# A change to a kernel

A Trainium2 kernel in raw Bass. Each change is traced through the code before it is run; then its result is given, and at the end why.

## The inputs

From the reference program:

~~~python
D_MODEL = 1024
BATCH = 1
SEQ = 512
DEPTH = 2
GRID_W = 64
D_MIX = D_MODEL
ATTN_WIDTH = D_MIX // 2
SSD_WIDTH = D_MIX - ATTN_WIDTH
HEAD_DIM = 64
N_Q_HEADS = ATTN_WIDTH // HEAD_DIM
N_KV_HEADS = 2
KV_WIDTH = N_KV_HEADS * HEAD_DIM
Q_BLOCK = 128
ROPE_THETA = 10000.0
ROPE_AXIS_DIM = HEAD_DIM // 2
SSD_HEAD_DIM = 64
SSD_HEADS = SSD_WIDTH // SSD_HEAD_DIM
SSD_GROUPS = 2
D_STATE = 128
D_CONV = 5
CONV_PAD = D_CONV // 2
CHUNK = 128
CONV_CH = SSD_WIDTH + 2 * SSD_GROUPS * D_STATE
DT_MIN = 0.001
DT_MAX = 0.1
D_IN_PROJ = ATTN_WIDTH + 2 * KV_WIDTH + SSD_WIDTH + CONV_CH + 2 * SSD_HEADS
D_FF = -(-8 * D_MODEL // (3 * 256)) * 256
EPS = 1e-6
DEPTH_2 = 1
HG_HEADS = 8
HG_HEAD_DIM = 128
HG_WIDTH = HG_HEADS * HG_HEAD_DIM
HG_CHUNK = 64
LRU_WIDTH = D_MODEL
LRU_HEADS = 8
LRU_HEAD_DIM = LRU_WIDTH // LRU_HEADS
LRU_CONV = 4
LRU_C = 8.0
CONV_WIDTH = D_MODEL
CONV_KERNEL = 31
N_BRANCH = 3
D_FF_2 = 2816
_first_inputs = second_inputs
_narrow_inputs = second_inputs
def setup_inputs(seed=0):
    out = dict(first_inputs(seed))
    for name, value in second_inputs(seed + 1).items():
        if name != "x":
            out[name + "_2"] = value
    return out
def setup_inputs(seed=0):
    import zlib
    import numpy as np
    out = dict(_drawn_inputs(seed))
    spreads = {}
    factors = {'q_norm_w': 8.0,
     'k_norm_w': 8.0,
     'cv_dw_b_2': 3.15,
     'cv_ln_g_2': 5.155,
     'cv_ln_b_2': 5.108}
    for name, (base, spread) in spreads.items():
        noise = np.random.default_rng([zlib.crc32(name.encode()), seed]).standard_normal(out[name].shape)
        drawn = base * np.exp(spread * noise) if base else spread * noise
        out[name] = __import__('jax').numpy.asarray(drawn.astype(out[name].dtype))
    for name, factor in factors.items():
        out[name] = (out[name] * factor).astype(out[name].dtype)
    return out
~~~

## The kernel

This version passes the check below. Parts that the changes do not touch are left out, as marked.

~~~python
import numpy as np
import concourse.bass as bass
from concourse import mybir
F32 = mybir.dt.float32
F32R = mybir.dt.float32r
U8 = mybir.dt.uint8
ALU = mybir.AluOpType
ACT = mybir.ActivationFunctionType
AX = mybir.AxisListType.X
P = 128
T = 512
D = 1024
DT = 8
FT = 22
NH = 8
CH = 4
RAW = 4
SPL = 4
LOOK = 3
SLOT = 1024
# ... lines 21 to 27 stand in the diff
LAST = len(LEVELS) + 2
TAPS = 31
MIX_PART = {"hf": 1024, "hq": 0, "hg": 3072, "ca": 6144, "cb": 7168}
MIX_ORDER = [(what, j + i) for j in range(0, 6, 2) for group in (("hf",), ("hq",), ("hg",), ("ca", "cb")) for i in range(2) for what in group]
MIX_ORDER += [(what, j) for group in (("hf", "hq", "hg"), ("ca", "cb")) for j in (6, 7) for what in group]
IN_ORDER = (4, 0, 10, 11, 12, 13, 14, 15, 1, 2, 3, 16, 17)
# ... lines 34 to 40 left out
ADD_SCALE = (1.0, 1.0, 1.0, 1.0, 0.5, 1.0, 0.5)
AFTER_FFN = {2: 0, 5: 1, 6: 2, 8: 3}
AFTER_NORM = {1: 2, 3: 5, 5: 6, 7: 8}
TOKEN_NORM = (0, 2, 6)
GROUP = {
    **dict.fromkeys(["xT", "bT", "zT", "pT"], "turn"),
# ... lines 47 to 53 stand in the diff
    **dict.fromkeys(["shi", "sq", "hsq", "rsq", "rosq", "csq", "sv"], "square"),
    **dict.fromkeys(["root", "hroot", "rroot", "roroot", "croot"], "rooted"),
    **dict.fromkeys(["hlo", "flo", "ylo", "yls", "sslo", "tlo"], "xlow"),
    **dict.fromkeys(["hhi", "fhi", "yhi", "yhs", "sshi", "thi"], "xhigh"),
}
def plan():
# ... lines 60 to 126 left out
SIGNALS = (
# ... lines 128 to 132 left out
    "dve_macc dve_cacc dve_max dve_merge dve_mul dve_nrm dve_own dve_pick dve_runb pe_run dve_rf dve_rf0 "
    "dve_rcs dve_root5 dve_rope dve_ry dve_scale dve_stadd dve_tap dve_ulo dve_w dve_w45 dve_xbt dve_xc dve_xd dve_xlow dve_xscale "
    "dve_xtd pool_ya dve_yl dve_yv dve_yz dve_zout pe_cums pe_dec pe_gates pe_lp pe_off pe_ones pe_pv pe_qk pe_prod "
    "pe_ro pe_sc pe_half pe_slot pe_st pe_token pe_turn pe_yb pe_yt act_ytc pool_sac pe_far pe_near dve_up dve_tots dve_warm dve_rolo act_dt act_qhigh dve_qlow "
).split()
TIMES = {
# ... lines 139 to 158 left out
    "cvsilu": (("act", 0.71467),), "low": (("dve", 1.23),), "ulo": (("dve", 0.80699),), "scale": (("dve", 1.192),),
    "hlo": (("dve", 0.39186),), "acc": (("dve", 0.38239),), "gs": (("dve", 1.005),), "mul": (("dve", 0.64242),),
# ... lines 161 to 164 left out
    "xc": (("dve", 1.2646),), "w": (("dve", 0.7),), "ya": (("pool", 0.64484),), "goff": (("dve", 1.5),),
    "gyb": (("dve", 2.0358),), "zout": (("dve", 0.35826),), "yz": (("act", 0.58785), ("dve", 0.93762),),
    "max": (("dve", 0.7),), "nrm": (("dve", 0.2),), "prs": (("act", 0.86353),), "yv": (("act", 0.37204), ("dve", 0.46663),),
    "hv": (("dve", 0.39296),), "cu": (("dve", 0.71489),), "rf": (("dve", 0.72479),), "tots": (("dve", 1.8794),),
    "up": (("dve", 0.46316),), "pick": (("dve", 0.38827),), "spread": (("act", 0.61122),), "half": (("act", 1.2432),),
    "ry": (("dve", 1.2117),), "ylo": (("dve", 0.6499),), "tap": (("dve", 0.75),), "xbt": (("dve", 1.6509),),
    "ldecay": (("act", 0.59921),), "lclip": (("dve", 1.8772),), "llog": (("act", 0.33339),), "ldiff": (("dve", 1.5808),),
# ... lines 172 to 178 stand in the diff
DELAY = {"v": 0.38043, "zsilu": 0.77358, "pace1": 0.37491, "pace2": 6.0781, "turned": 0.81963, "sums": 0.30369, "ss": 1.401,
         "hsum": 0.075925, "picked": 0.55886, "lru": 5.6906, "sq": 0.27228, "third": 0.17664, "merged": 0.20081, "until": 0.087442}
MAIN_BANKS = (4, 6, 7)
HANDOVER = 0.17528
LOG_EXP = "natural_log_exp_and_others"
FUNCTIONS = {
    **dict.fromkeys("root hroot hsq rroot dta ex dexp gsq exp small rln dd eb roroot ldecay llog lmult croot".split(), LOG_EXP),
    **dict.fromkeys("silu zsilu xsilu cvsilu qsilu gsilu".split(), "silu"),
    **dict.fromkeys("fk qsig gsig cbsig gact bsig".split(), "sigmoid"),
# ... lines 188 to 194 left out
class Order:
    def __init__(self):
# ... lines 197 to 201 left out
        self.bank, self.after = {}, {}
# ... lines 203 to 206 left out
        self.slot_of, self.final, self.low, self.rhs, self.token = {}, {}, {}, {}, {}
        self.first, self.pair_of, self.product_end, self.products = {}, {}, {}, 0
# ... lines 209 to 212 left out
    def add(self, *step):
        group = GROUP.get(step[0], step[0])
        self.count[group] = self.n[step] = self.count.get(group, 0) + 1
        self.steps.append(step)
        t = self.now
        if FUNCTIONS.get(step[0], self.functions) != self.functions:
            self.functions = FUNCTIONS[step[0]]
            self.engine_end["act"] += 1.28
        for engine, us in TIMES.get(step[0], ()):
            t = self.engine_end[engine] = max(t, self.engine_end[engine]) + us
            if engine == "pe":
                self.now = t
            t += HANDOVER
        self.end[step] = t
        return step
# ... lines 228 to 232 left out
    def free(self, key, *evictions):
# ... lines 234 to 236 left out
        self.bank_end[b] = max(self.end[step] for _, step in evictions)
    def load(self):
        if self.next_load < len(self.slots):
            self.add("load", self.next_load)
            self.next_load += 1
    def advance(self, look=LOOK):
        while self.next_split < min(self.next_slot + look, self.used + SPL, len(self.slots)):
            k = self.next_split
            self.next_split += 1
            self.spawn(self.split(k, self.add("high", k)))
    def split(self, k, high):
        yield from self.until(high)
        self.low[k] = self.add("low", k)
        self.load()
    def slot(self, name, i, r0, c0):
        k = self.next_slot
        self.next_slot += 1
        s = self.slots[k]
        assert s[:3] + (s[4],) == (name, i, r0, c0), (s, name, i, r0, c0)
        self.advance()
        self.run(lambda: k in self.low)
        return k
    def release(self):
        self.used += 1
        self.advance()
# ... lines 262 to 269 left out
    def beat(self):
        while any(c[0] <= self.now for c in self.chains):
# ... lines 272 to 274 left out
    def fill(self, time):
        while self.filler and self.engine_end["dve"] <= time + AHEAD:
# ... lines 277 to 281 left out
    def drain(self):
        while self.filler:
# ... lines 284 to 288 left out
    def run(self, ready=None):
        while self.chains and not (ready and ready()):
# ... lines 291 to 295 left out
    def until(self, *steps):
        while any(self.end.get(s, self.now + 1) > self.now for s in steps):
            yield 0.1
    def added(self, *steps):
        while any(s not in self.n for s in steps):
            yield 0.1
    def room(self, count=1, ring="side"):
        while sum(b not in self.held and self.bank_end[b] <= self.now for b in self.ring[ring]) < count:
            yield 0.1
    def product(self, p, rhs, name, i, c0, rows=((0, DT),)):
# ... lines 306 to 308 left out
        for r0, nr in rows:
            k = self.slot(name, i, r0, c0)
            for r in range(nr):
                self.slot_of[p, r0 + r] = (k, r, nr)
# ... lines 313 to 317 left out
    def product_group(self, rhs, wanted, needs={}):
# ... lines 319 to 322 left out
        for r in range(DT):
            if r in needs:
                self.run(lambda: needs[r] in self.n)
            for p, _, _, _ in wanted:
                self.slot_of[p, r] = (self.final[p], r, DT)
# ... lines 328 to 331 left out
    def product_tokens(self, p, rhs, name, i, c0, rescaled=None):
# ... lines 333 to 335 left out
        for r0 in range(0, DT, 2):
            k = self.slot(name, i, r0, c0)
            self.slot_of[p, r0] = k
# ... lines 339 to 360 left out
    def product_wide(self, p, rhs, name, i, c0, rescaled):
# ... lines 362 to 366 left out
        for r in range(DT):
            k = self.slot(name, i, r, c0)
            self.slot_of[p, r] = k
# ... lines 370 to 379 left out
    def rescale(self, m, p, r0):
        self.run(lambda: ("root", m) in self.n)
        for j in (r0, r0 + 1):
            self.x["scale", m, j] = self.x_now[j]
            self.add("scale", m, j)
        for j in (r0, r0 + 1):
            self.after["hhi", m, j] = (p, j if (p, j) in self.slot_of else r0)
# ... lines 387 to 406 left out
    def mean_square(self, m):
# ... lines 408 to 413 left out
        if m == 5:
            yield DELAY["ss"]
# ... lines 416 to 435 left out
    def ffn(self, f, gate, up, down, i, up0):
        m = NORM_FFN[f]
        for pair in SEVEN:
            at_ = self.slots.index((gate, i, 0, DT, pair * P, P))
            self.pair_of[at_] = self.pair_of[at_ + 1] = (f, pair)
        self.x["sv", f] = list(self.x_now)
        self.advance(SPL)
        self.spawn(self.mean_square(m))
        self.product_group(("U", m), [(("gate", f, 0), gate, i, 0), (("up", f, 0), up, i, up0)])
# ... lines 445 to 447 left out
        for part, rows in zip(PARTS, DOWN):
            for j in part:
                if j + 1 in SEVEN:
                    self.spawn(self.weight_sums(f, j + 1))
                if j in SEVEN:
                    self.seven(f, gate, up, i, up0, j)
                else:
                    self.eight(f, gate, up, i, up0, j)
                self.add("fhi", f, j)
                self.add("flo", f, j)
                if m == 5 and 5 <= j < 5 + DT // 2:
                    self.run(lambda: ("sd", f) in self.n)
# ... lines 460 to 464 left out
            for j in range(DT):
                if part is not PARTS[-1]:
                    self.product(("part", f, j), ("F", f), down, i, j * P, rows)
                    self.x["padd", f, j] = self.x_now[j]
                    self.x_now[j] = self.add("padd", f, j)
# ... lines 470 to 475 left out
    def eight(self, f, gate, up, i, up0, j):
        m = NORM_FFN[f]
        if j > 0:
            self.product(("gate", f, j), ("U", m), gate, i, j * P)
        self.free(("gate", f, j), ("dve_gs", self.add("gs", f, j)))
        self.add("silu", f, j)
        if j > 0:
            self.product(("up", f, j), ("U", m), up, i, up0 + j * P)
        self.free(("up", f, j), ("dve_mul", self.add("mul", f, j)))
    def seven(self, f, gate, up, i, up0, j):
        keys = ("seven", f, j, 0), ("seven", f, j, 1), ("seven", f, j, 2)
        for key in keys:
            self.take(key)
        slots = self.slot(gate, i, 0, j * P), self.slot(up, i, 0, up0 + j * P)
        self.slot_of["seven", f, j] = slots
        self.run(lambda: ("tlo", f, j, 1) in self.n)
# ... lines 492 to 511 left out
        self.add("mul", f, j)
    def combined(self, f):
        yield self.add("sv", f)
        for k in range(4):
            if k < 3:
                done = self.add("ss", f, k)
            else:
                done = self.add("sd", f)
            yield done
            yield self.add("sshi", f, k)
# ... lines 522 to 528 stand in the diff
            yield ("thi", f, j, k)
            self.add("tlo", f, j, k)
    def last_tile(self, f, down, i, j):
        p = ("out", ADD_FFN[f], j)
        self.rhs[p] = ("F", f)
        self.take((*p, 0))
        self.take((*p, 1))
        for r0, nr in DOWN[-1]:
            k = self.slot(down, i, r0, j * P)
            for r in range(nr):
                self.slot_of[p, r0 + r] = (k, r, nr)
# ... lines 540 to 543 left out
        for r in PARTS[-1]:
            _, i, nr = self.slot_of[p, r]
# ... lines 546 to 550 left out
    def last_half(self, h):
        self.add("hadd", h)
        yield self.add("hsq", h)
# ... lines 554 to 556 left out
        yield self.add("hsum", h)
# ... lines 558 to 628 left out
    def attention(self, l):
        yield from self.until(("v", l))
        for u in range(NH // 2 * CH):
# ... lines 632 to 636 left out
            while self.tokens_wait:
# ... lines 638 to 652 left out
    def to_tokens(self, l):
# ... lines 654 to 657 left out
        for i in range(2):
            self.take(("xT", l, i), "side")
            last = self.add("xT", l, i)
        yield last
# ... lines 662 to 751 left out
    def ssd_gate(self, l, c, offs):
        yield from self.until(("zout", l, c - 2) if c >= 2 else ("stadd", l, 2, 1))
        self.add("ya", l, c)
# ... lines 755 to 831 left out
    def recurrences(self, *pair):
# ... lines 833 to 837 left out
        for k in range(len(LEVELS) + 1):
            if k > 0:
                for i in pair:
                    up = self.add("up", i, k)
# ... lines 842 to 845 left out
            for i in pair:
                last = self.add("lp", i, k)
# ... lines 848 to 1123 left out
        for _ in range(2):
# ... lines 1125 to 1131 left out
def build(nc, xkeep, stream, xin, vecs, consts, masks, limits, rope, hbias, gates, out):
# ... lines 1133 to 1175 left out
    WT = sb("WT", 200, [2, T]), sb("WT2", 214, [2, T])
# ... lines 1177 to 1195 left out
    DTR = sb("DTR", 206.25, [CH, 16])
# ... lines 1197 to 1205 left out
    SD = sb("SD", 130, [7, CH, 16])
# ... lines 1207 to 1221 left out
    QB, KB = (QKF[:, i * T:(i + 2) * T].rearrange("p (a b) -> p a b", a=2) for i in (0, 2))
# ... lines 1223 to 1230 left out
    SGA = sb("SGA", 152, [2, T])
# ... lines 1232 to 1254 left out
    S = {name: nc.alloc_semaphore(name) for name in SIGNALS}
# ... lines 1256 to 1260 left out
    s_w = [nc.alloc_semaphore(f"s_w{i}") for i in range(RAW)]
# ... lines 1262 to 1264 left out
    for _, _, _, nr, _, ncol in o.slots:
# ... lines 1266 to 1277 left out
    def slot_tiles(k):
        part = slice(0, o.slots[k][3] * o.slots[k][5])
        return WR[:, k % RAW, part], WHI[:, k % SPL, part], WLO[:, k % SPL, part]
# ... lines 1281 to 1286 left out
    def block_weights(f, j, u):
        k_gate, k_up = o.slot_of["seven", f, j]
# ... lines 1289 to 1330 left out
        def wait_ge(self, sem, value):
            if self.passed.get(id(sem), 0) < value:
                self.passed[id(sem)] = value
                self.engine.wait_ge(sem, value)
    def weights_split(q, k):
        q.wait_ge(S["dve_low"], n[o.low[k]])
    def emptied(q, key):
        for signal, step in o.after[key]:
# ... lines 1339 to 1358 left out
    def tensor_engine(e):
# ... lines 1360 to 1367 left out
        for _ in range(3):
            e.matmul(PS[7][:, :], WARM[:, 0:P], WARM[:, :], start=True, stop=True)
        for step in o.steps:
            kind, *a = step
            if kind == "row":
# ... lines 1373 to 1382 left out
                if right == "H":
                    xhi, xlo = HHI[:, r, :], HLO[:, r, :]
                    q.wait_ge(S["dve_xlow"], n["hlo", of[0], r])
# ... lines 1386 to 1388 left out
                elif right == "split" and of[0] == 3:
                    xhi, xlo = MHI[:, r, :], MLO[:, r, :]
                    q.wait_ge(S["dve_xlow"], n["yls", 3, r])
                elif right == "F":
                    xhi, xlo = FHI[:, r % PART, :], FLO[:, r % PART, :]
                    q.wait_ge(S["dve_xlow"], n["flo", of[0], r])
                else:
# ... lines 1396 to 1400 left out
                    elif right == "heads":
                        q.wait_ge(S["dve_xlow"], n["ylo", r])
                    else:
                        q.wait_ge(S["dve_xlow"], n["yls", of[0], r])
# ... lines 1405 to 1409 left out
            elif kind == "srow":
                f, j, u, r = a
                bank, half, fresh = PRODUCTS[u]
                k_gate, k_up = o.slot_of["seven", f, j]
                out = PS[o.bank["seven", f, j, bank]][:, HALVES[half]]
                if r == 0:
# ... lines 1416 to 1420 left out
                    elif u == 1:
                        q.wait_ge(S["dve_xlow"], n["tlo", f, j, 1])
                        q.wait_ge(S["dve_xlow"], n["sslo", f, 3])
# ... lines 1424 to 1512 left out
            elif kind == "hrow":
# ... lines 1514 to 1521 left out
                q.wait_ge(S["dve_xlow"], n["flo", o.rhs[p][1], r])
# ... lines 1523 to 1529 left out
            elif kind == "hsum":
                h, = a
                q.wait_ge(S["act_square"], n["hsq", h])
# ... lines 1533 to 1640 left out
            elif kind == "qk":
# ... lines 1642 to 1645 left out
                for i in range(2):
                    emptied(q, ("qk", l, 2 * u + i))
                    out, left = PS[o.bank["qk", l, 2 * u + i]][:, :], query(2 * m + i)[:, c * P:(c + 1) * P]
                    e.matmul(out, left, KDS[0][:, m // 2, :], start=True, stop=False)
                    t = e.matmul(out, left, KDS[1][:, m // 2, :], start=False, stop=True)
# ... lines 1651 to 1666 left out
            elif kind == "lp":
                j, k = a
                emptied(q, step)
                left, right = KB[:, j % 2, :], QB[:, j % 2, :]
                if k > 0:
                    q.wait_ge(S["dve_up"], n["up", j, k])
# ... lines 1673 to 1676 left out
                if k < len(LEVELS):
                    for c in range(CH):
                        for b in (0, 64):
                            block = slice(c * P + b, c * P + b + 64)
                            t = e.matmul(out[b:b + 64, 64 * c:64 * c + 64], left[:, block], right[:, block], start=True, stop=True)
                else:
                    for c in range(CH):
                        t = e.matmul(out[64 * (c % 2):64 * (c % 2) + 64, 64 * (c // 2):64 * (c // 2) + 64],
                                     left[:, c * P:c * P + 64], right[:, c * P + 64:(c + 1) * P], start=True, stop=True)
                t.then_inc(S["pe_lp"], 1)
            elif kind == "near":
# ... lines 1688 to 1691 left out
                q.wait_ge(S["dve_up"], n["up", j, LAST - 1])
                e.matmul(PS[o.bank["crossa", j]][:, 0:P], kx[:, 0:P], qx[:, P:2 * P], start=True, stop=True)
                e.matmul(PS[o.bank["crossb", j]][:, 2 * P:3 * P], kx[:, 2 * P:3 * P], qx[:, 3 * P:T], start=True, stop=True).then_inc(S["pe_near"], 1)
            elif kind == "far":
                j, = a
                kx, qx = KB[:, j % 2, :], QB[:, j % 2, :]
                q.wait_ge(S["dve_up"], n["up", j, LAST])
# ... lines 1699 to 1737 left out
    def scalar_engine(e):
        q = Waits(e)
        own = [0]
        def settle(instruction):
            own[0] += 1
            instruction.then_inc(S["act_own"], 1)
            q.wait_ge(S["act_own"], own[0])
        def inverse_root(dst, src, count, eps, signal):
            settle(e.activation(dst, src, ACT.Ln, bias=eps, scale=1.0 / count))
            e.activation(dst, dst, ACT.Exp, scale=-0.5).then_inc(S[signal], 1)
# ... lines 1748 to 1750 left out
        for step in o.steps:
# ... lines 1752 to 1756 left out
            if kind == "high":
                k, = a
                raw, hi, lo = slot_tiles(k)
                q.wait_ge(s_w[k % RAW], 16 * (k // RAW + 1))
                if k >= SPL:
                    q.wait_ge(S["pe_slot"], k - SPL + 1)
                if k in o.pair_of and k - 1 in o.pair_of:
                    hi, raw = hi[:, T:2 * T], raw[:, T:2 * T]
                e.copy(hi, raw).then_inc(S["act_high"], 1)
            elif kind == "sv":
# ... lines 1767 to 1771 left out
                for r in range(4):
                    t = e.activation(SV[:, r, :], X[:, 4 + r, HALVES[1]], ACT.Copy, scale=norm_weight(NORM_FFN[f], 4 + r))
                t.then_inc(S["act_square"], 1)
            elif kind == "sshi":
                f, k = a
                q.wait_ge(S["dve_scale"], n["ss", f, k] if k < 3 else n["sd", f])
                if k == 3:
                    for r in range(4):
                        t = e.activation(SUMS[3][:, r, :], SV[:, r, :], ACT.Copy, scale=norm_weight(NORM_FFN[f], r))
                    settle(t)
# ... lines 1782 to 1788 stand in the diff
                       ).then_inc(S["act_xhigh"], 1)
            elif kind == "snap":
                f, j, k = a
                q.wait_ge(S["dve_xlow"], n["tlo", f, j, 1])
                q.wait_ge(S["pe_prod"], o.product_end[f, j, 2 * k])
                e.copy((P1, Q5)[k], PS[o.bank["seven", f, j, 2 * k]][:, HALVES[0]]).then_inc(S["act_uhi"], 1)
            elif kind == "uhi":
# ... lines 1796 to 1799 left out
                e.activation(HHI[:, j, :], X[:, j, :], ACT.Copy, scale=norm_weight(m, j)).then_inc(S["act_uhi"], 1)
            elif kind == "sq":
                m, j = a
                x_ready(q, o.x[step])
                if m in AFTER_FFN:
                    q.wait_ge(S["dve_mul"], n["mul", AFTER_FFN[m], FT - 1])
# ... lines 1806 to 1811 left out
                if m == 5:
                    e.activation(HF[:, 1, :] if j == 0 else SQ[:, 1, :], X[:, j, :], ACT.Square, scale=VEC[:, NORM_COLUMN[4] + j:NORM_COLUMN[4] + j + 1])
# ... lines 1814 to 1817 left out
            elif kind == "root":
# ... lines 1819 to 1822 left out
                if m == 5:
                    settle(e.activation(ACC[:, :], total, ACT.Ln, bias=vec("eps"), scale=1.0 / D))
                    e.activation(RS[:, :], ACC[:, :], ACT.Exp, scale=-1.0).then_inc(S["act_root5"], 1)
                    settle(e.activation(ACC[:, :], ACC[:, :], ACT.Exp, scale=-0.5))
                    q.wait_ge(S["dve_root5"], 1)
                    settle(e.activation(RS[:, :], RS[:, :], ACT.Ln, bias=vec("eps"), scale=1.0 / D))
                    e.activation(RS[:, :], RS[:, :], ACT.Exp, scale=-0.5).then_inc(S["act_rooted"], 1)
                elif m in TOKEN_NORM:
                    e.activation(RS[:, :], total, ACT.Ln, bias=vec("eps"), scale=1.0 / D)
                    settle(e.activation(RSC[:, :], PS[o.bank["sum", m, 1]][:, 0:CH], ACT.Ln, bias=vec("eps"), scale=1.0 / D))
                    e.activation(RSC[:, :], RSC[:, :], ACT.Exp, scale=-0.5)
                    e.activation(RS[:, :], RS[:, :], ACT.Exp, scale=-0.5).then_inc(S["act_rooted"], 1)
# ... lines 1835 to 1842 left out
            elif kind == "hsq":
                h, = a
                q.wait_ge(S["dve_add"], n["hadd", h])
                q.wait_ge(S["dve_acc"], n["acc", 8, DT - 3])
                e.activation(SQ[:, (DT - 1) % 2, HALVES[h]], X[:, DT - 1, HALVES[h]], ACT.Square).then_inc(S["act_square"], 1)
            elif kind == "hroot":
                h, = a
                q.wait_ge(S["pe_ones"], n["hsum", h])
                q.wait_ge(S["dve_xlow"], n["flo", 3, FT - 1])
                inverse_root(HF[:, 1, HALVES[h]], PS[o.bank["sum", 8, h]][:, HALVES[h]], D, vec("eps"), "act_rooted")
            elif kind == "hhi":
                m, j = a
                q.wait_ge(S["dve_scale"], n["scale", m, j])
                q.wait_ge(S["pe_slot"], o.slot_of[o.after[step]] + 1)
# ... lines 1857 to 1861 left out
            elif kind == "fhi":
                f, j = a
                q.wait_ge(S["dve_mul"], n["mul", f, j])
# ... lines 1865 to 1867 left out
            elif kind == "zsilu":
# ... lines 1869 to 1872 left out
                e.activation(Z[:, c, 0:WIDE], PS[o.bank["z", l, c]][:, 0:WIDE], ACT.Silu, scale=RSC[:, c:c + 1])
                e.activation(Z[:, c, WIDE:T], rest, ACT.Silu, scale=RSC[:, c:c + 1]).then_inc(S["act_zsilu"], 1)
# ... lines 1875 to 1881 left out
            elif kind == "conv0":
                l, j = a
                done(q, ("xbc", l, j))
                e.activation(XBC[:, j, :], PS[o.bank["xbc", l, j]][:, :], ACT.Copy, scale=col(l, "cw", 16 + j)).then_inc(S["act_conv0"], 1)
# ... lines 1886 to 1896 left out
            elif kind == "v":
# ... lines 1898 to 1900 left out
                for c in range(CH):
                    at_ = 256 * (c % 2) + T - WIDE
                    t = e.activation(V[:, c, :], PS[o.bank["z", l, "rest", c // 2]][:, at_:at_ + P], ACT.Copy, scale=RSC[:, c:c + 1])
                t.then_inc(S["act_v"], 1)
            elif kind == "rsq":
                l, t = a
                q.wait_ge(S["act_raw"], n["raw", l, 2 + t])
                q.wait_ge(S["dve_xlow"], n["hlo", 2 * l, DT - 1])
# ... lines 1909 to 1917 left out
            elif kind == "qhi":
# ... lines 1919 to 1922 left out
                for src, high, low in halves(l, t):
                    last = e.copy(high, src)
                last.then_inc(S["act_qhigh"], 1)
# ... lines 1926 to 1941 left out
            elif kind == "dta":
                l, = a
                q.wait_ge(S["dve_chain"], 2 * l + 1)
                e.activation(SD[:, 1, :, :], SD[:, 0, :, :], ACT.Exp, scale=-1.0).then_inc(S["act_chain"], 1)
# ... lines 1946 to 1975 left out
            elif kind == "yz":
                l, i = a
                q.wait_ge(S["pe_turn"], n["zT", l, i])
                e.activation(YHI[:, 4 + i, :], PS[o.bank["zT", l, i]][:, :], ACT.Copy, scale=col(l, "sn", i)).then_inc(S["act_yz"], 1)
# ... lines 1980 to 1989 left out
            elif kind == "prs":
# ... lines 1991 to 1993 left out
                e.activation(PRS[PR_OF[i]], PRS[PR_OF[i]], ACT.Copy, scale=RIN[:, k:k + 1]).then_inc(S["act_prs"], 1)
# ... lines 1995 to 2006 left out
            elif kind == "small":
# ... lines 2008 to 2010 left out
                e.activation(SMT[:, 1, :], SMT[:, 1, :], ACT.Exp, scale=-1.0).then_inc(S["act_chain"], 1)
                q.wait_ge(S["dve_chain"], 7)
                e.activation(SMT[:, 3, :], SMT[:, 2, :], ACT.Ln).then_inc(S["act_chain"], 1)
            elif kind == "fk":
# ... lines 2015 to 2018 left out
                if j >= 2:
                    q.wait_ge(S["dve_up"], n["up", j - 2, LAST])
# ... lines 2021 to 2023 left out
                e.activation(KB[:, p, :], PS[o.bank["hf", j]][:, :], ACT.Sigmoid, bias=NEGB[:, j:j + 1], scale=-1.0).then_inc(S["act_fk"], 1)
# ... lines 2025 to 2072 left out
            elif kind == "rosq":
# ... lines 2074 to 2078 left out
                if j > 0:
                    q.wait_ge(S["dve_xlow"], n["ylo", j - 1])
# ... lines 2081 to 2091 left out
            elif kind == "cv0":
# ... lines 2093 to 2096 left out
                e.activation(CVA[:, j % 2, :], CU[:, j, :], ACT.Identity, bias=vec("cvb", j),
                             scale=vec("cvw", 8 * (TAPS - 1) + j)).then_inc(S["act_cv0"], 1)
# ... lines 2099 to 2114 left out
            elif kind == "xb0":
# ... lines 2116 to 2119 left out
                else:
                    q.wait_ge(S["dve_xlow"], n["ylo", 7])
                e.activation(XBS[j % 2][:, :], LX[:, j % 2, :], ACT.Identity, bias=vec("lcb", j), scale=vec("lcw", 24 + j)).then_inc(S["act_xb0"], 1)
            elif kind == "gact":
# ... lines 2124 to 2129 left out
                e.activation(GT[:, :], GR[:, :], ACT.Tanh, scale=C8[:, j:j + 1]).then_inc(S["act_tanh"], 1)
            elif kind == "ldecay":
                j, = a
                e.activation(GA[:, :], GR[:, :], ACT.Exp, scale=C8[:, j:j + 1])
            elif kind == "llog":
                j, = a
                q.wait_ge(S["dve_gt"], n["lclip", j])
                settle(e.activation(GM[:, :], GT[:, :], ACT.Ln, scale=-2.0))
                e.activation(GT[:, :], GT[:, :], ACT.Ln, bias=vec("one"), scale=-1.0).then_inc(S["act_gln"], 1)
            elif kind == "lmult":
                j, = a
                q.wait_ge(S["dve_gd"], n["ldiff", j])
                e.activation(GM[:, :], GM[:, :], ACT.Exp, scale=0.5).then_inc(S["act_gm"], 1)
# ... lines 2143 to 2167 left out
            elif kind == "mu":
                q.wait_ge(S["pe_ones"], n["mean",])
                q.wait_ge(S["dve_yl"], n["yl", 7])
                e.activation(LMU[:, :], PS[o.bank["mean",]][:, :], ACT.Copy, scale=1.0 / D).then_inc(S["act_mu"], 1)
# ... lines 2172 to 2180 left out
            elif kind == "cvsilu":
                j, = a
                q.wait_ge(S["dve_cscale"], n["cscale", j])
                e.activation(CU[:, j, :], CU[:, j, :], ACT.Silu, bias=vec("cvn", j), scale=vec("cvg", j)).then_inc(S["act_cvsilu"], 1)
    def vector_engine(e):
# ... lines 2186 to 2188 left out
        def settle(instruction):
            own[0] += 1
            instruction.then_inc(S["dve_own"], 1)
            q.wait_ge(S["dve_own"], own[0])
        q.wait_ge(s_head, 16)
        for step in o.steps:
            kind, *a = step
            if kind == "low":
                k, = a
                raw, hi, lo = slot_tiles(k)
                q.wait_ge(S["act_high"], n["high", k])
                if k in o.pair_of and k - 1 in o.pair_of:
                    raw, hi, lo = raw[:, T:2 * T], hi[:, T:2 * T], lo[:, T:2 * T]
                e.tensor_tensor(lo, raw, hi.bitcast(F32), ALU.subtract).then_inc(S["dve_low"], 1)
            elif kind == "ss":
# ... lines 2204 to 2208 left out
                if k > 0:
                    q.wait_ge(S["dve_scale"], n["ss", f, k - 1])
# ... lines 2211 to 2217 left out
                t.then_inc(S["dve_scale"], 1)
            elif kind == "sd":
                f, = a
                q.wait_ge(S["dve_scale"], n["ss", f, 0])
                e.tensor_tensor(SV[:, :, :], X[:, 0:4, HALVES[1]], X[:, 0:4, HALVES[0]], ALU.subtract).then_inc(S["dve_scale"], 1)
            elif kind == "sslo":
                f, k = a
# ... lines 2225 to 2244 stand in the diff
                e.tensor_tensor(TLO[:, 2 * k:2 * k + 2, :].rearrange("p u c -> p (u c)"), WT[k][:, :, :].rearrange("p u c -> p (u c)"),
                                THI[:, 2 * k:2 * k + 2, :].rearrange("p u c -> p (u c)").bitcast(F32), ALU.subtract
                                ).then_inc(S["dve_xlow"], 1)
            elif kind == "dd":
                f, j = a
                q.wait_ge(S["act_uhi"], n["snap", f, j, 0])
                q.wait_ge(S["pe_prod"], o.product_end[f, j, 1])
                e.tensor_tensor(DD, PS[o.bank["seven", f, j, 1]][:, HALVES[0]], P1, ALU.subtract).then_inc(S["dve_gs"], 1)
            elif kind == "ww":
                f, j = a
                q.wait_ge(S["pe_prod"], o.product_end[f, j, 5])
                settle(e.tensor_tensor(WW, PS[o.bank["seven", f, j, 1]][:, HALVES[0]], P1, ALU.subtract))
                if j >= 2:
                    q.wait_ge(S["dve_mul"], n["mul", f, j - 2])
                e.tensor_tensor(SQ[:, j % 2, HALVES[1]], PS[o.bank["seven", f, j, 0]][:, HALVES[1]], WW, ALU.subtract
                                ).then_inc(S["dve_gs"], 1)
            elif kind == "gs" and a[1] in SEVEN:
                f, j = a
                rooted(q, NORM_FFN[f])
                q.wait_ge(S["pe_slot"], o.slot_of["seven", f, j][0] + 1)
                e.tensor_tensor(SQ[:, j % 2, HALVES[0]], PS[o.bank["seven", f, j, 0]][:, HALVES[0]], RS[:, HALVES[0]], ALU.mult)
                q.wait_ge(S["dve_gs"], n["ww", f, j])
                e.tensor_tensor(SQ[:, j % 2, HALVES[1]], SQ[:, j % 2, HALVES[1]], RS[:, HALVES[1]], ALU.mult).then_inc(S["dve_gs"], 1)
            elif kind == "cc":
# ... lines 2269 to 2272 left out
                q.wait_ge(S["pe_slot"], o.slot_of["seven", f, j][1] + 1)
                e.tensor_tensor(UP2[:, HALVES[0]], PS[o.bank["seven", f, j, 2]][:, HALVES[0]], DD, ALU.add).then_inc(S["dve_gs"], 1)
            elif kind == "mul" and a[1] in SEVEN:
# ... lines 2276 to 2279 left out
                e.tensor_tensor(HF[:, j % 2, :], SQ[:, j % 2, :], UP2, ALU.mult).then_inc(S["dve_mul"], 1)
            elif kind == "padd":
# ... lines 2282 to 2323 left out
            elif kind == "scale":
# ... lines 2325 to 2327 left out
                if j >= 2:
                    q.wait_ge(S["dve_xlow"], n["hlo", m, j - 2])
                e.scalar_tensor_tensor(HF[:, j % 2, :], X[:, j, :], norm_weight(m, j), RS[:, :], ALU.mult, ALU.mult).then_inc(S["dve_scale"], 1)
# ... lines 2331 to 2339 left out
            elif kind == "hlo":
                m, j = a
                q.wait_ge(S["act_xhigh"], n["hhi", m, j])
                e.tensor_tensor(HLO[:, j, :], HF[:, j % 2, :], HHI[:, j, :].bitcast(F32), ALU.subtract).then_inc(S["dve_xlow"], 1)
            elif kind == "gs":
                f, j = a
                rooted(q, NORM_FFN[f])
                done(q, ("gate", f, j))
                if j >= 2:
                    q.wait_ge(S["dve_mul"], n["mul", f, j - 2])
                e.tensor_tensor(SQ[:, j % 2, :], PS[o.bank["gate", f, j]][:, :], RS[:, :], ALU.mult).then_inc(S["dve_gs"], 1)
            elif kind == "mul":
                f, j = a
                q.wait_ge(S["act_silu"], n["silu", f, j])
                done(q, ("up", f, j))
                if j >= 2:
                    q.wait_ge(S["act_xhigh"], n["fhi", f, j - 2])
                e.tensor_tensor(HF[:, j % 2, :], SQ[:, j % 2, :], PS[o.bank["up", f, j]][:, :], ALU.mult).then_inc(S["dve_mul"], 1)
            elif kind == "flo":
                f, j = a
                q.wait_ge(S["act_xhigh"], n["fhi", f, j])
                e.tensor_tensor(FLO[:, j % PART, :], HF[:, j % 2, :], FHI[:, j % PART, :].bitcast(F32), ALU.subtract).then_inc(S["dve_xlow"], 1)
# ... lines 2362 to 2373 left out
            elif kind == "hadd":
# ... lines 2375 to 2386 left out
            elif kind == "hscale":
# ... lines 2388 to 2390 left out
                if j == DT - 1:
                    q.wait_ge(S["dve_add"], n["hadd", h])
# ... lines 2393 to 2436 left out
            elif kind == "qlo":
                l, t = a
                q.wait_ge(S["act_qhigh"], n["qhi", l, t])
                for src, high, low in halves(l, t):
                    last = e.tensor_tensor(low, src, high.bitcast(F32), ALU.subtract)
                last.then_inc(S["dve_qlow"], 1)
# ... lines 2443 to 2446 left out
            elif kind == "dta":
                l, = a
                x0, sd = DTR[:, :, :], [SD[:, i, :, :] for i in range(7)]
                q.wait_ge(S["dve_dt"], n["dt", l])
                settle(e.tensor_scalar(sd[0], x0, -1.0, None, ALU.mult))
                e.tensor_tensor(sd[0], sd[0], x0, ALU.max).then_inc(S["dve_chain"], 1)
                q.wait_ge(S["act_chain"], 3 * l + 1)
                e.tensor_scalar(sd[2], sd[1], 1.0, None, ALU.add).then_inc(S["dve_chain"], 1)
                q.wait_ge(S["act_chain"], 3 * l + 3)
                q.wait_ge(S["dve_chain"], 2 * l + 2)
                settle(e.tensor_scalar(sd[2], sd[2], -1.0, None, ALU.add))
                settle(e.tensor_tensor(sd[2], sd[1], sd[2], ALU.subtract))
                e.tensor_scalar(sd[0], x0, 0.0, None, ALU.max)
                settle(e.tensor_tensor(sd[3], sd[3], sd[2], ALU.add))
                settle(e.tensor_tensor(sd[4], sd[0], sd[3], ALU.add))
                q.wait_ge(S["act_chain"], 3 * l + 2)
                settle(e.tensor_scalar(SD[:, 5, 0, :], SD[:, 5, 0, :], -1.0, None, ALU.mult))
                e.tensor_tensor(sd[6], sd[4], SD[:, 5, 0, :].unsqueeze(1).to_broadcast([P, CH, 16]), ALU.mult).then_inc(S["dve_da"], 1)
# ... lines 2465 to 2528 left out
            elif kind == "goff":
# ... lines 2530 to 2532 left out
                q.wait_ge(S["pool_ya"], n["ya", l, c])
# ... lines 2534 to 2626 left out
            elif kind == "up":
# ... lines 2628 to 2633 left out
                elif k < LAST:
                    h = 2 ** (k - 2)
                    q.wait_ge(S["dve_tots"], n["tots", j])
                    q.wait_ge(S["dve_up"], n["up", j, k - 1])
# ... lines 2638 to 2656 left out
            elif kind == "ry":
# ... lines 2658 to 2660 left out
                if j > 0:
                    q.wait_ge(S["dve_xlow"], n["ylo", j - 1])
                settle(e.scalar_tensor_tensor(HF[:, 0, :], PS[o.bank["ro", j]][:, :], vec("hgn"), RS[:, :], ALU.mult, ALU.mult))
                e.tensor_tensor(HF[:, 0, :], HF[:, 0, :], GB[:, j % 2, :], ALU.mult).then_inc(S["dve_ry"], 1)
            elif kind == "ylo":
                j, = a
                q.wait_ge(S["act_xhigh"], n["yhi", j])
                e.tensor_tensor(YLO[:, j, :], HF[:, 0, :], YHI[:, j, :].bitcast(F32), ALU.subtract).then_inc(S["dve_xlow"], 1)
# ... lines 2669 to 2705 left out
            elif kind == "merge":
                x, j = a
                gate = SGA[:, j % 2, :] if x < 2 else third_gate(j)
# ... lines 2709 to 2711 left out
                if x == 0:
                    e.tensor_tensor(MG[:, j, :], gate, got, ALU.mult).then_inc(S["dve_merge"], 1)
                else:
                    settle(e.tensor_tensor(gate, gate, got, ALU.mult))
                    q.wait_ge(S["dve_merge"], n["merge", x - 1, j])
                    e.tensor_tensor(MG[:, j, :], MG[:, j, :], gate, ALU.add).then_inc(S["dve_merge"], 1)
            elif kind == "yls":
# ... lines 2719 to 2722 left out
                e.tensor_tensor(lo[:, j, :], src, hi[:, j, :].bitcast(F32), ALU.subtract).then_inc(S["dve_xlow"], 1)
# ... lines 2724 to 2746 left out
                e.tensor_tensor(CU[:, j, :], CU[:, j, :], RS[:, :], ALU.mult).then_inc(S["dve_cscale"], 1)
    def gpsimd_engine(e):
        q = Waits(e)
        for step in o.steps:
            kind, *a = step
            if kind == "spill":
# ... lines 2753 to 2758 stand in the diff
                e.dma_start(LIM[:, :, :], limits).then_inc(s_lim, 16)
            elif kind == "back":
                i, j = a
                if j == 0 and i < 2:
                    q.wait_ge(S["dve_yz"], n["yz", i, 3])
                    q.wait_ge(S["dve_yv"], n["yv", i, 2 * NH - 1])
                elif j == 0:
                    q.wait_ge(S["dve_xlow"], n["yls", 1, 7])
                e.dma_start(X[:, j, :], xkeep[:, j * T:(j + 1) * T]).then_inc(s_back[j], 16)
            elif kind == "ya":
# ... lines 2769 to 2778 left out
                e.tensor_tensor(by_head(YA[:, :]), by_head(XST[:, c, :]), heads_by(col(l, "dsk", 0, 8)), ALU.mult).then_inc(S["pool_ya"], 1)
# ... lines 2780 to 2785 left out
    def sync_engine(e):
        q = Waits(e)
        e.dma_start(VEC[:, 0:DT], vecs[:, 0:DT]).then_inc(s_head, 16)
        for step in o.steps:
# ... lines 2790 to 2793 left out
            elif kind == "constants":
                e.dma_start(VEC[:, DT:nvec], vecs[:, DT:nvec]).then_inc(s_con, 16)
                e.dma_start(CON[:, :, :], consts).then_inc(s_con, 16)
            elif kind == "load":
                k, = a
# ... lines 2799 to 2805 stand in the diff
            elif kind == "tables":
                l, = a
                if l > 0:
                    q.wait_ge(S["pe_slot"], o.final["out", 1, 7] + 1)
                e.dma_start(COS[:, :], rope[:, 0:T]).then_inc(s_rope, 16)
# ... lines 2811 to 2829 left out
            elif kind == "gwload":
                j, = a
                if j < 2:
                    q.wait_ge(S["dve_up"], n["up", 6, LAST])
# ... lines 2834 to 2871 left out
def kernel(**inputs):
# ... lines 2873 to 2875 left out
    a = {k: np.asarray(v) for k, v in inputs.items()}
# ... lines 2877 to 2931 left out
~~~

## The check

Each version is built for the chip and then run in the instruction-level simulator with its race detector on. The run must end, and the outputs must be finite and agree with the reference within bounds. A version can fail by a data race, a semaphore race, a deadlock, NaN or inf, wrong values, a read of memory that it has not written, or a refusal by the build. The simulator fills memory that was never written with NaN and refuses most reads of bytes that still belong to an earlier tile.

## Change 1, to the kernel above

~~~diff
--- before.py
+++ after.py
@@ -21,7 +21,7 @@
 PARTS = (range(0, 11), range(11, 22))
 PART = 11
 DOWN = (((0, 6), (6, 5)), ((11, 6), (17, 5)))
-SEVEN = range(4, FT, 2)
+SEVEN = range(5, FT, 2)
 PRODUCTS = ((0, 0, True), (1, 0, True), (2, 0, True), (0, 1, False), (0, 0, False), (1, 0, False), (2, 0, False))
 HALVES = (slice(0, T // 2), slice(T // 2, T))
 LEVELS = (1, 2, 4, 8, 16, 32, 64)
@@ -47,7 +47,8 @@
     **dict.fromkeys(["add", "hadd", "padd"], "add"),
     **dict.fromkeys(["uhi", "snap"], "uhi"),
     **dict.fromkeys(["gs", "dd", "ww", "cc"], "gs"),
-    **dict.fromkeys(["scale", "ss", "sd", "tsum"], "scale"),
+    **dict.fromkeys(["scale", "ss", "sd"], "scale"),
+    **dict.fromkeys(["ya", "tsum"], "ya"),
     **dict.fromkeys(["xscale", "hscale"], "xscale"),
     **dict.fromkeys(["sum", "hsum", "rmm", "romm", "cmm", "mean"], "ones"),
     **dict.fromkeys(["acc", "slo"], "acc"),
@@ -172,7 +173,7 @@
     "lmult": (("act", 0.62954),), "lscan": (("dve", 1.732),), "yl": (("dve", 0.46665),), "merge": (("dve", 1.9494),),
     "hrow": (("pe", 0.28709),), "srow": (("pe", 0.36),), "snap": (("act", 0.4),), "dd": (("dve", 0.45),), "ww": (("dve", 1.0),),
     "cc": (("dve", 0.95),), "sv": (("act", 1.4),), "ss": (("dve", 1.8),), "sd": (("dve", 1.25), ("act", 1.4)), "sshi": (("act", 1.03),),
-    "sslo": (("dve", 1.23),), "tsum": (("dve", 3.0),), "thi": (("act", 1.03),), "tlo": (("dve", 1.23),), "padd": (("dve", 2.5532),), "hadd": (("dve", 0.48237),), "hsq": (("act", 0.63007),), "hsum": (("pe", 0.51453),),
+    "sslo": (("dve", 1.23),), "tsum": (("pool", 1.2),), "thi": (("act", 1.03),), "tlo": (("dve", 1.23),), "padd": (("dve", 2.5532),), "hadd": (("dve", 0.48237),), "hsq": (("act", 0.63007),), "hsum": (("pe", 0.51453),),
     "hroot": (("act", 1.5269),), "hscale": (("dve", 0.75962),), "yls": (("dve", 0.24215),), "cen": (("dve", 1.2194),),
     "cscale": (("dve", 0.59131),),
 }
@@ -522,7 +523,8 @@
             self.add("sslo", f, k)
     def weight_sums(self, f, j):
         yield from self.added(("sslo", f, 3))
-        yield self.add("tsum", f, j)
+        for i in range(4):
+            yield self.add("tsum", f, j, i)
         for k in range(2):
             self.add("thi", f, j, k)
         for k in range(2):
@@ -1782,7 +1784,7 @@
                 e.copy(SHI[:, k, :, :].rearrange("p r t -> p (r t)"), combination(f, k)).then_inc(S["act_xhigh"], 1)
             elif kind == "thi":
                 f, j, k = a
-                q.wait_ge(S["dve_scale"], n["tsum", f, j])
+                q.wait_ge(S["pool_ya"], n["tsum", f, j, 2 * k + 1])
                 if j - 2 in SEVEN:
                     q.wait_ge(S["pe_slot"], o.slot_of["seven", f, j - 2][1] + 1)
                 e.copy(THI[:, 2 * k:2 * k + 2, :].rearrange("p u c -> p (u c)"), WT[k][:, :, :].rearrange("p u c -> p (u c)")
@@ -2225,20 +2227,6 @@
                 q.wait_ge(S["act_xhigh"], n["sshi", f, k])
                 e.tensor_tensor(SLO[:, k, :, :].rearrange("p r t -> p (r t)"), combination(f, k),
                                 SHI[:, k, :, :].rearrange("p r t -> p (r t)").bitcast(F32), ALU.subtract).then_inc(S["dve_xlow"], 1)
-            elif kind == "tsum":
-                f, j = a
-                k_gate, k_up = o.slot_of["seven", f, j]
-                (gate, _, _), (up, _, _) = slot_tiles(k_gate), slot_tiles(k_up)
-                for k in (k_gate, k_up):
-                    q.wait_ge(s_w[k % RAW], 16 * (k // RAW + 1))
-                if j - 2 in SEVEN:
-                    q.wait_ge(S["dve_mul"], n["mul", f, j - 2])
-                else:
-                    q.wait_ge(S["dve_xlow"], n["sslo", f, 3])
-                settle(e.tensor_tensor(WT[0][:, 0, :], gate[:, 0:T], up[:, 0:T], ALU.add))
-                e.tensor_tensor(WT[1][:, 0, :], up[:, 0:T], up[:, T:2 * T], ALU.add)
-                settle(e.tensor_tensor(WT[0][:, 1, :], WT[0][:, 0, :], up[:, T:2 * T], ALU.add))
-                e.tensor_tensor(WT[1][:, 1, :], WT[0][:, 1, :], gate[:, T:2 * T], ALU.add).then_inc(S["dve_scale"], 1)
             elif kind == "tlo":
                 f, j, k = a
                 q.wait_ge(S["act_xhigh"], n["thi", f, j, k])
@@ -2753,6 +2741,22 @@
                 for done_x in o.x[step]:
                     x_ready(q, done_x)
                 e.dma_start(xkeep, X[:, :, :].rearrange("p a b -> p (a b)")).then_inc(s_spill, 16)
+            elif kind == "tsum":
+                f, j, i = a
+                k_gate, k_up = o.slot_of["seven", f, j]
+                (gate, _, _), (up, _, _) = slot_tiles(k_gate), slot_tiles(k_up)
+                if i == 0:
+                    for k in (k_gate, k_up):
+                        q.wait_ge(s_w[k % RAW], 16 * (k // RAW + 1))
+                    if j - 2 in SEVEN:
+                        q.wait_ge(S["dve_mul"], n["mul", f, j - 2])
+                    else:
+                        q.wait_ge(S["dve_xlow"], n["sslo", f, 3])
+                else:
+                    q.wait_ge(S["pool_ya"], n[step] - 1)
+                left, right = ((gate[:, 0:T], up[:, 0:T]), (WT[0][:, 0, :], up[:, T:2 * T]), (up[:, 0:T], up[:, T:2 * T]),
+                               (WT[0][:, 1, :], gate[:, T:2 * T]))[i]
+                e.tensor_tensor(WT[i // 2][:, i % 2, :], left, right, ALU.add).then_inc(S["pool_ya"], 1)
             elif kind == "limits":
                 l, = a
                 q.wait_ge(S["dve_rope"], n["rope", l, 4])
@@ -2799,7 +2803,7 @@
                 if k >= RAW:
                     q.wait_ge(S["dve_low"], n[o.low[k - RAW]])
                     if k - RAW in o.pair_of:
-                        q.wait_ge(S["dve_scale"], n[("tsum", *o.pair_of[k - RAW])])
+                        q.wait_ge(S["pool_ya"], n[("tsum", *o.pair_of[k - RAW], 3)])
                 size = o.slots[k][3] * o.slots[k][5]
                 src = stream[offset[k]:offset[k] + P * size].rearrange("(p n) -> p n", p=P)
                 e.dma_start(WR[:, k % RAW, 0:size], src).then_inc(s_w[k % RAW], 16)
~~~

### Trace

1. The diff in order.
 - `SEVEN = range(5, FT, 2)`: tiles 5, 7, ..., 21 (nine) replace 4, 6, ..., 20 (nine).
 - `GROUP`: "tsum" leaves the "scale" count and joins "ya" in a count "ya".
 - `TIMES`: one tsum step is 1.2 us on "pool", was 3.0 us on "dve".
 - `weight_sums`: four tsum steps (i = 0..3) in place of one.
 - `thi`: waits for `pool_ya` at tsum 2k+1, was `dve_scale`.
 - The Vector tsum block goes: its two `s_w` waits, the `dve_mul`/`sslo` wait, two settles, four adds into WT, one `dve_scale` increment.
 - A GpSimd tsum block comes: the same waits at i = 0, a `pool_ya` wait for i > 0, one add into WT per step, one `pool_ya` increment.
 - `load`: waits for `pool_ya` at tsum 3 before a slot of WR is overwritten.

2. Are operands legal for GpSimd? `left, right` come from WR and WT, both in SBUF, and the output is `WT[i // 2][:, i % 2, :]`, also SBUF. No PSUM operand appears. Each operand is [128, 512]. Legal.

3. Are the four sums right? i=0: WT[0][0] = gate lo + up lo. i=1: WT[0][1] = WT[0][0] + up hi. i=2: WT[1][0] = up lo + up hi. i=3: WT[1][1] = WT[0][1] + gate hi. These equal the removed four. `thi` k=0 reads WT[0], ready after i=1; k=1 reads WT[1], ready after i=3. Values agree.

4. Does the count of `pool_ya` hold? `ya` increments it once and each tsum once, all on GpSimd, and `n` counts the joint group in step order. The Trainium skill says consecutive Pool instructions are no barrier between Q7 cores, yet each core here reads and writes its own partitions, and steps i > 0 also wait for `n[step] - 1`. The old "scale" count loses both the step and its increment. Consistent.

5. Is WT reused too early? tsum j at i=0 waits for `mul` j-2. That step stands on the Vector queue after tlo of j-2: `seven` runs until `("tlo", f, j, 1) in self.n` before it adds `mul`. tlo waits for thi, so these two readers of WT are finished. Closed for 7, 9, 11, ...; tile 5 waits for `sslo` instead.

6. WR reuse: a load of k with k - RAW in a pair waits for tsum 3 of that pair, the last reader. Closed by `("tsum", *o.pair_of[k - RAW], 3)`.

7. Now the new SEVEN against PARTS = 0..10 and 11..21. The spawn is `if j + 1 in SEVEN: self.spawn(self.weight_sums(f, j + 1))`. Formerly the even tiles put the spawns at j = 3, 5, 7, 9 for 4, 6, 8, 10 in the first part, and at j = 11, ..., 19 for 12, ..., 20 in the second. No spawn crossed the parts. Now j = 4, 6, 8 spawn 5, 7, 9; j = 10 spawns 11. Tile 10 is the last of part 0 and tile 11 the first of part 1. Between them stand the down products `self.product(("part", f, j), ("F", f), down, i, j * P, rows)` for eight j with rows ((0,6),(6,5)).

8. Slots by hand. `slot` takes them strictly in sequence, asserting each against the call. Tile 10 is now an `eight` tile: let its gate be g and its up g+1. The down products take 8 × 2 = 16 slots, g+2..g+17. `seven` for 11 then takes gate g+18 and up g+19. An ordinary spawn, say at j = 6 for 7, has the pair only two slots behind tile 6's own two, so its loads are near.

9. When do the steps of tile 11 enter the program? `weight_sums` first does `yield from self.added(("sslo", f, 3))`, long true by then. It then adds tsum 0 with no test that slots g+18 and g+19 have been loaded. Four tsums cost about 4 × (1.2 + 0.175) = 5.5 us of modelled time, after which `thi` k=0 and k=1 are added. The gate and up products of tile 10 are 16 row steps; the row time is not printed, but `hrow` alone models 0.287 us. The down part adds 8 × 11 = 88 row steps. So thi for 11 is placed during tile 10 or early in the down products, while the program has at most a few of the 16 down slots behind it.

10. Can the scheduler have emitted loads that far? `advance` adds "high" only for k < next_slot + 3 and k < used + 4, and each split adds one further load after its "low". With RAW = 4, load k on the sync queue waits for `dve_low` of k-4. Load g+19 therefore needs low g+15, which needs `high` of g+15. That high is added only once next_slot + 3 > g+15, so next_slot ≥ g+13, thirteen slots past tile 10's gate: the sixth down tile.

11. Run the machine. GpSimd meets tsum(11, 0) and waits for `s_w` of g+18 and g+19. ScalarE meets thi(11, 0) and waits for `pool_ya` at tsum(11, 1). The Trainium skill states that the ScalarE queue is strict FIFO, and the wait stands in its program ahead of `high` for the later down slots, such as g+10. Without those highs there is no `dve_low` for them, no load of g+14 and later, hence no load of g+18 or g+19. tsum waits for the load, the load for low, low for high, high stands behind thi, and thi waits for tsum. The cycle closes.

12. Could moving the sums to GpSimd have broken it? It frees the Vector queue from the tsum wait, but `thi` on ScalarE and `tlo` on Vector still stand in order ahead of the needed splits. Could late emission of thi save it? It would need the chain to sleep until about the sixth down tile, some 60 down rows on. Bodies of `spawn`, `beat` and lines 460 to 464 are left out; the printed generator has no gate on the load, and its yielded steps end after a few microseconds of modelled time.

13. Other parity effects: `SQ[:, j % 2]` and `HF[:, j % 2]` are indexed symmetrically, and the j-2 waits keep the same parity. Tile 21 becomes a `seven` tile, and `mul` FT-1 still exists under that name. No second fault is needed.

14. Weighing: the arithmetic and the new semaphore use close. The spawn of tile 11 before sixteen down slots gives a cycle among ScalarE, GpSimd, the load queue and Vector, in the first FFN, whatever the timing on the machine. The forecast is a deadlock; residual doubt rests on the chain scheduler's unseen lines.

Verdict before the run: it deadlocks (chance of passing: 8 in 100).

### Result

The version deadlocked.

~~~text
DeadlockException: Deadlock detected!
simulate(): machine quiescent with 15 timeline(s) still parked — deadlock:
  Core 0: DVE waits for ACT, ACT waits for PL, PL waits for SP, SP waits for DVE.
  Core 0: DVE is stuck at I-17637 (TensorTensor, kernel.py:2233): act_xhigh (Sem137) is 28 and must be >= 29. ACT I-23095 (TensorCopy, kernel.py:1790) would add 1, but ACT is stuck at it; 203 more instructions would add to it.
  Core 0: ACT is stuck at I-23095 (TensorCopy, kernel.py:1790): pool_ya (Sem190) is 16 and must be >= 18. PL I-26337 (TensorTensor, kernel.py:2759) would add 1, but comes 1 instruction after I-26336, where PL is stuck; 135 more instructions would add to it.
  Core 0: PL is stuck at I-26336 (Event
~~~

## Trying a fix

Steps 10 and 11 found it: `pool_ya` 16 is four `ya` plus tiles 5, 7, 9; 18 is `tsum` (0, 11, 1), and I-26336, where the message is cut, is likely the `s_w` wait of `tsum` (0, 11, 0). `weight_sums` must await the pair's last `load`, which keeps odd SEVEN and Pool sums.

~~~diff
--- before.py
+++ after.py
@@ -523,5 +523,6 @@
             self.add("sslo", f, k)
     def weight_sums(self, f, j):
-        yield from self.added(("sslo", f, 3))
+        last = max(k for k, pair in self.pair_of.items() if pair == (f, j))
+        yield from self.added(("sslo", f, 3), ("load", last))
         for i in range(4):
             yield self.add("tsum", f, j, i)
~~~

Each `tsum` and `thi` now enters after the up slot's `load`, whose `dve_low` wait names an earlier step, so ScalarE can no longer block the splits it needs. The pair's successors in WR wait for `tsum` 3, which of the loads needs only those ahead of them. The risks are a left-out `run()` that drains all chains before the down slots, which would then never end, and a fault of tile 21 as a `seven` tile that the deadlock hid. Chance of passing: 77 in 100.

The patched version passed the check.

The run confirms that awaiting `("load", last)` before the sums ends the deadlock and that no second fault showed; it was not run on a chip. It cures the fault and keeps odd `SEVEN` and the GpSimd sums. What it gives up is the queuing of tile 11's sums ahead of the loads that they read. The forecast's `run()` that drains all chains was a guess at left-out lines, and the build ended.

## Why change 1 failed

The deciding rule, that an in-order queue does not pass a blocked wait, comes from the skill page and the message. In the passing kernel `range(4, FT, 2)` put no spawn across the parts, so a pair stood only two slots behind the tile at which its sums were spawned. A chip would likely hang too (not run).

The trace in hindsight. The forecast was right. Steps 8 to 11 decided it: the pair at g+18, g+19, the load of g+19 needing `low` of g+15, and that `high` needing next_slot at least g+13. Step 11 closes the cycle through `high` behind `thi`; the message closes it through DVE, stuck at `tlo` with the `low` behind it. Both blocks hold, and step 12 names the second. Steps 9 and 12 rested on the left-out bodies of `spawn` and `beat`; the result settles that `thi` was placed too early. Step 13 found no second fault, and the patched version, with tile 21 still a `seven` tile, passed.

To carry over. When a change shifts which tiles use a precomputed sum, count the weight slots between the point where the sum is queued and its load, and check that no split that load needs stands behind the sum's consumers on an in-order engine.
